# A change to a kernel

A Trainium2 kernel in Tile. Each change is traced through the code before it is run; then its result is given, and at the end why.

## The inputs

From the reference program:

~~~python
D_MODEL = 1024
BATCH = 1
SEQ = 2048
DEPTH = 1
HEAD_DIM = 64
M_HEADS = 4
M_WIDTH = M_HEADS * HEAD_DIM
M_CONV = 4
M_CHUNK = 64
M_NORM_EPS = 1e-6
R_HEADS = 4
R_WIDTH = R_HEADS * HEAD_DIM
R_DECAY_LORA = 32
R_AAA_LORA = 32
R_GATE_LORA = 64
R_LN_EPS = 64e-5
A_HEADS = 4
A_QK_DIM = HEAD_DIM
A_V_DIM = 2 * HEAD_DIM
A_WIDTH = A_HEADS * A_V_DIM
A_BLOCK = 128
A_NORM_EPS = 1e-5
MIX_WIDTH = M_WIDTH + R_WIDTH + A_WIDTH
D_FF = 4 * D_MODEL
NORM_EPS = 1e-6
M_SEGS = (M_WIDTH, M_WIDTH, M_WIDTH, M_WIDTH, M_HEADS, M_HEADS)
R_SEGS = (R_WIDTH, R_WIDTH, R_WIDTH, R_DECAY_LORA, R_AAA_LORA, R_GATE_LORA)
A_SEGS = (A_HEADS * 2 * A_QK_DIM, A_HEADS * 2 * A_QK_DIM, A_WIDTH)
M_PROJ = sum(M_SEGS)
R_PROJ = sum(R_SEGS)
A_PROJ = sum(A_SEGS)
IN_PROJ = M_PROJ + R_PROJ + A_PROJ
kernel_name = 'hybrid_mlstm_rwkv7_diffattn'
_first_inputs = setup_inputs
_narrow_inputs = setup_inputs
~~~

The reference program's inputs, by name, type and shape:

~~~text
x: float32 [1, 2048, 1024]
norm1_g: float32 [1, 1024]
w_in: float32 [1, 1024, 3464]
m_conv_w: float32 [1, 4, 512]
m_conv_b: float32 [1, 512]
m_b_i: float32 [1, 4]
m_b_f: float32 [1, 4]
m_norm_g: float32 [1, 256]
r_mu: float32 [1, 896]
r_w0: float32 [1, 256]
r_w_up: float32 [1, 32, 256]
r_a0: float32 [1, 256]
r_a_up: float32 [1, 32, 256]
r_g_up: float32 [1, 64, 256]
r_k_k: float32 [1, 256]
r_k_a: float32 [1, 256]
r_r_k: float32 [1, 4, 64]
r_ln_g: float32 [1, 256]
r_ln_b: float32 [1, 256]
a_lq1: float32 [1, 64]
a_lk1: float32 [1, 64]
a_lq2: float32 [1, 64]
a_lk2: float32 [1, 64]
a_norm_g: float32 [1, 512]
w_out: float32 [1, 1024, 1024]
norm2_g: float32 [1, 1024]
w_ff_up: float32 [1, 1024, 4096]
w_ff_down: float32 [1, 4096, 1024]
final_g: float32 [1024]
~~~

## The kernel

This version passes the check below. Parts that the changes do not touch are left out, as marked.

~~~python
import math
from contextlib import ExitStack
import numpy as np
import concourse.bass as bass
import concourse.tile as tile
from concourse import mybir
from concourse.masks import make_identity
from concourse._compat import with_exitstack
F32 = mybir.dt.float32
F32R = mybir.dt.float32r
BF16 = mybir.dt.bfloat16
I32 = mybir.dt.int32
# ... lines 13 to 17 left out
P = 128
S = 2048
D = 1024
FF = 4096
KT = 8
T = 512
# ... lines 24 to 26 left out
NPC = 2 * NC
# ... lines 28 to 34 left out
def load(nc, i, out, in_):
    (nc.sync if i % 2 == 0 else nc.scalar).dma_start(out, in_)
class Env:
    pass
# ... lines 39 to 45 left out
def consts(ctx, tc, e, vf, vg, lw, hb, tb, lq, cm):
    e.cp = ctx.enter_context(tc.tile_pool(name="const", bufs=1))
    e.vf = e.cp.tile([P, NV], F32, name="vf")
    with tc.high_priority():
        tc.nc.sync.dma_start(e.vf, vf)
    with tc.tile_pool(name="tmp0", bufs=1) as tp, Lane(tc, 90000):
        consts_(ctx, tc, e, tp, vg, lw, hb, tb, lq, cm)
def consts_(ctx, tc, e, tp, vg, lw, hb, tb, lq, cm):
    nc = tc.nc
    cp = e.cp
    def ct(name, shape, dt=F32):
        return cp.tile(shape, dt, name=name)
# ... lines 58 to 83 left out
    lqt = tp.tile([P, 4, 64], F32, name="lqt")
    nc.scalar.dma_start(lqt, lq.partition_broadcast(P))
    lt = tp.tile([P, 2, 64], F32, name="lamt")
    ls = tp.tile([P, 2], F32, name="lams")
# ... lines 88 to 91 left out
    nc.vector.tensor_tensor(e.nlam, ls[:, 1:2], ls[:, 0:1], ALU.subtract)
# ... lines 93 to 99 left out
    mkf = tp.tile([P, P], F32, name="amkf")
# ... lines 101 to 105 left out
def rsqrt(nc, e, y, x, t):
    nc.gpsimd.tensor_tensor(y, x, e.nhalf[:, 0:x.shape[-1]], ALU.pow)
# ... lines 108 to 110 left out
def bcast_rows(nc, e, dg, ps, col):
    n = col.shape[1]
    d3 = dg.rearrange("p (a b) -> p a b", a=n)
    nc.vector.tensor_tensor(d3, e.ident.unsqueeze(1).to_broadcast([P, n, P]), col.unsqueeze(2).to_broadcast([P, n, P]), ALU.mult)
    nc.tensor.matmul(ps, e.ones, dg, start=True, stop=True)
def norm(tc, e, sp, raw, pp, ptag, src, gofs, emit, w=T, order=range(KT)):
    nc = tc.nc
    n = w // P
    acc = sp.tile([P, T], F32, name="nacc", tag="nacc", bufs=1)[:, :w]
    for k in range(KT):
        if k == 0:
            nc.scalar.activation(acc, src[k], AF.Square)
        else:
            sq = raw()[:, :w]
            nc.scalar.activation(sq, src[k], AF.Square)
            nc.vector.tensor_tensor(acc, acc, sq, ALU.add)
    ps = pp.tile([P, T], F32, name="nps", tag=ptag)
    for tt in range(n):
        nc.tensor.matmul(ps[:, tt:tt + 1], acc[:, tt * P:(tt + 1) * P], e.ones[:, 0:1], start=True, stop=True)
# ... lines 130 to 132 left out
    ps = pp.tile([P, T], F32, name="nps", tag=ptag)[:, :w]
    bcast_rows(nc, e, raw()[:, :w], ps, sm[:, 1])
    nc.scalar.copy(acc, ps)
    for k in order:
        emit(k, src[k], e.vf[:, gofs + k:gofs + k + 1], acc)
def split(nc, hi, lo, src, lo_eng):
    nc.scalar.activation(hi, src, AF.Copy)
    lo_eng.tensor_tensor(lo, src, hi.bitcast(F32), ALU.subtract)
def mm3(nc, out, pairs):
    n = len(pairs)
    for i, (sh, sl, mh, ml) in enumerate(pairs):
# ... lines 144 to 146 left out
class Weights:
    def __init__(s, tc, e, wp, bufs=6, width=512):
        s.tc, s.e, s.wp, s.bufs, s.width = tc, e, wp, bufs, width
    def get(s, src, cols, kt=KT):
        tc, nc = s.tc, s.tc.nc
        w = kt * cols // 4
        kq = kt // 4
        parts = []
        with tc.high_priority():
            for q in range(4):
                raw = s.wp.tile([P, s.width], F32, name="wraw", tag="wraw", bufs=3)
                hi = s.wp.tile([P, s.width], F32R, name="whi", tag="whi", bufs=s.bufs)
                lo = s.wp.tile([P, s.width], F32R, name="wlo", tag="wlo", bufs=s.bufs)
                s.e.dq += 1
                if kq:
                    load(nc, s.e.dq, raw[:, 0:w].rearrange("p (k c) -> p k c", k=kq), src[:, q * kq:(q + 1) * kq, :])
                else:
                    load(nc, s.e.dq, raw[:, 0:w], src[:, q // 2, q % 2 * w:(q % 2 + 1) * w])
                split(nc, hi[:, 0:w], lo[:, 0:w], raw[:, 0:w], nc.gpsimd)
                parts.append((hi, lo))
        def f(k, c0, c1):
            q, o = (k // kq, k % kq * cols) if kq else (2 * k + c0 // w, -(c0 // w) * w)
            return tuple(t[:, o + c0:o + c1] for t in parts[q])
        return f
class Proj:
    def __init__(s, ctx, tc, e, xt, pools):
        s.tc, s.e, s.xt = tc, e, xt
        s.hhi, s.hlo, s.rst, s.rcol = {}, {}, {}, {}
        s.last = e.cp.tile([P, 5], F32, name="last")
        tc.nc.gpsimd.memset(s.last, 0.0)
# ... lines 177 to 180 left out
        s.hp = ctx.enter_context(tc.tile_pool(name="hp", bufs=1))
        s.w = Weights(tc, e, ctx.enter_context(tc.tile_pool(name="wp1", bufs=2)), 5, 528)
        s.xp = ctx.enter_context(tc.tile_pool(name="xp", bufs=2))
        s.pd = ctx.enter_context(tc.tile_pool(name="pd", bufs=2, space=PSUM))
        d, a, m, i, c, l = (s.pd, "pd"), *[(pools[k], k) for k in ("pa", "pm", "pi", "pc", "pl")]
        s.pn, s.more = (l, i), ((d, d, m, m), (a, c, d, d))
    def raw(s, half, c, k):
        x = s.xp.tile([P, T], F32, name="xk", tag="xk", bufs=3)
        load(s.tc.nc, k, x, s.xt[half * 2 + c, k])
        return x
    def first(s, wi, wg):
        with s.tc.using_default_side("right"), s.tc.tile_pool(name="x0", bufs=1) as x0:
            with s.tc.high_priority():
                xs = [[x0.tile([P, T], F32, name=f"x0_{c}{k}") for k in range(KT)] for c in range(2)]
                for c in range(2):
                    for k in range(KT):
                        s.tc.nc.sync.dma_start(xs[c][k], s.xt[c, k])
                for c in range(2):
                    s.scaled(0, c, lambda k: xs[c][k], lambda: x0.tile([P, T], F32, name="sq", tag="sq", bufs=8))
            s.evp = (x0, 8)
            with Lane(s.tc, 1000000):
                s.cols_r(wi, wg, range(2))
            s.evp = (s.ep, 3)
    def ev(s, name="ev", dt=F32, w=T):
        pool, bufs = s.evp
        return pool.tile([P, w], dt, name=name, tag="ev", bufs=bufs)
    def features(s, half, c, known):
        s.half, s.known = half, known
        hi = s.hp.tile([P, KT, T], F32R, name="hhi", tag=f"hhi{c}")
        lo = s.hp.tile([P, KT, T], F32R, name="hlo", tag=f"hlo{c}")
        s.hhi[c], s.hlo[c] = hi, lo
        s.rst[c] = s.xp.tile([P, T], F32, name="nrst", tag=f"nrst{c}", bufs=1)
        return hi, lo, s.rst[c]
    def scaled(s, half, c, src, sq):
        tc, e = s.tc, s.e
        nc = tc.nc
        hi, lo, acc = s.features(half, c, False)
        for k in range(KT):
            x, g = src(k), e.vf[:, V_N1 + k:V_N1 + k + 1]
            nc.scalar.activation(hi[:, k], x, AF.Copy, scale=g)
            nc.vector.scalar_tensor_tensor(lo[:, k], x, g, hi[:, k].bitcast(F32), ALU.mult, ALU.subtract)
        s.keep(half, c)
        s.rcol[c] = s.stats(half, c, src, acc, sq)
    def stats(s, half, c, src, acc, sq=None):
        tc, e = s.tc, s.e
        nc = tc.nc
        for k in range(KT):
            x = src(k)
            if k == 0:
                nc.scalar.activation(acc, x, AF.Square)
            else:
                y = sq() if sq else x
                nc.scalar.activation(y, x, AF.Square)
                nc.vector.tensor_tensor(acc, acc, y, ALU.add)
        pool, tag = s.pn[c if sq else 0]
        with Lane(tc, -10000) if sq else ExitStack():
            ps = pool.tile([P, T], F32, name="nps", tag=tag)
            for tt in range(4):
                nc.tensor.matmul(ps[:, tt:tt + 1], acc[:, tt * P:(tt + 1) * P], e.ones[:, 0:1], start=True, stop=True)
# ... lines 240 to 244 left out
            nc.scalar.copy(acc, ps)
            nc.sync.dma_start(e.rstd[half][c], acc[0:1])
        return sm[:, 1]
    def second(s):
        for c in range(2):
            acc = s.xp.tile([P, T], F32, name="nrs2", tag="nrs2", bufs=1)
            s.stats(1, c, lambda k: s.raw(1, c, k), acc)
# ... lines 252 to 254 left out
    def again(s, half, known):
        nc = s.tc.nc
        with s.tc.high_priority():
            for c in range(2):
                hi, lo, rst = s.features(half, c, known)
                if not known:
                    nc.sync.dma_start(rst, s.e.rstd[half][c].partition_broadcast(P))
                for q in range(4):
                    for t, d in ((hi, 0), (lo, 1)):
                        load(nc, q, t[:, 2 * q:2 * q + 2].bitcast(F32), s.e.feat[half][c][d][:, 2 * q:2 * q + 2])
    def start(s, half):
        nc = s.tc.nc
        with s.tc.high_priority():
            for c in range(2):
                hi, lo, rst = s.features(half, c, True)
                nc.sync.dma_start(rst, s.e.rstd[half][c].partition_broadcast(P))
                for k in range(KT):
                    x = s.raw(half, c, k)
                    nc.vector.scalar_tensor_tensor(x, x, s.e.vf[:, V_N1 + k:V_N1 + k + 1], rst, ALU.mult, ALU.mult)
                    split(nc, hi[:, k], lo[:, k], x, nc.vector if k % 2 else nc.gpsimd)
                s.keep(half, c)
    def feat(s, src, cols, out, pools=None):
        nc = s.tc.nc
        w = s.w.get(src, cols)
        for c in range(2):
            for j in range(0, cols, P):
                m = min(P, cols - j)
                pool, tag = (s.pd, "pd") if pools is None else pools[2 * c + j // P]
                ps = pool.tile([P, T], F32, name="pd", tag=tag)
                mm3(nc, ps[:m], [(*w(k, j, j + m), s.hhi[c][:, k], s.hlo[c][:, k]) for k in range(KT)])
                with s.tc.high_priority():
                    out(j // P, c, ps[:m])
    def token(s, src, dst, gates=None):
        nc = s.tc.nc
        m = 256 if gates is None else 264
        w = s.w.get(src, m)
        for tt in range(8):
# ... lines 292 to 294 left out
            with s.tc.high_priority():
# ... lines 296 to 298 left out
                if gates is not None:
# ... lines 300 to 306 left out
    def hilo(s, dsthi, dstlo):
        nc = s.tc.nc
        def f(j, c, ps):
# ... lines 310 to 316 left out
            nc.vector.tensor_tensor(l_, ps, h_.bitcast(F32), ALU.subtract)
# ... lines 318 to 320 left out
    def shift(s, i, c, ps, dst):
# ... lines 322 to 325 left out
        nc.gpsimd.tensor_copy(t[:, 0:1], s.last[:, i:i + 1])
# ... lines 327 to 331 left out
        nc.gpsimd.tensor_copy(s.last[:, i:i + 1], t[:, T:T + 1])
# ... lines 333 to 348 left out
    def cols_r(s, wi, wg, units):
# ... lines 350 to 353 left out
        for u in units:
            if u < 2:
                s.feat(wi[u], 256, out(u), None if half else s.more[u])
            elif u == 2:
# ... lines 358 to 386 left out
class Rwkv:
    def __init__(s, tc, e, rp, pa, pm, pi, pc):
        s.tc, s.e, s.rp, s.pp = tc, e, rp, dict(pa=pa, pm=pm, pi=pi, pc=pc)
        nc = tc.nc
        G = nc.gpsimd
# ... lines 392 to 408 left out
        for i in range(3):
            xe, xo = t(f"XE{i}", [P, 2, NC, 192]), t(f"XO{i}", [P, 2, NC, 192])
            for h2, x_ in enumerate((xe, xo)):
                b = HS[h2]
                G.tensor_copy(x_[b].rearrange("p a c x -> p (a c) x")[:, :, 128:192], e.ident[b, b].unsqueeze(1).to_broadcast([64, 2 * NC, 64]))
            s.X.append((xe, xo))
        s.n = 0
    def tl(s, name, shape, bufs=1, tag=None):
        return s.rp.tile(shape, F32, name=name, tag=tag or name, bufs=bufs)
    def ps(s, w=512, name="pm"):
        return s.pp[name].tile([P, 512], F32, name=name, tag=name)[:, 0:w]
    def prepare(s, g):
        tc, e, tl, ps = s.tc, s.e, s.tl, s.ps
        nc = tc.nc
        V, A, G, PE = nc.vector, nc.scalar, nc.gpsimd, nc.tensor
# ... lines 424 to 430 left out
        A.activation(lt[0:32], pm_[0:32, 4], AF.Tanh)
        V.tensor_copy(lt[32:64], pm_[32:64, 4])
        A.activation(lt[64:128], pm_[64:128, 4], AF.Tanh, scale=0.5)
        V.tensor_scalar(lt[64:128], lt[64:128], 0.5, 0.5, ALU.mult, ALU.add)
        sig, a = tl("rsig", [P, 2, n]), tl("ra", [P, 2, n], 2)
        for i, dst in enumerate((sig, a)):
# ... lines 437 to 440 left out
            for t in range(2):
                A.activation(dst[:, t], q[:, t * n:(t + 1) * n], AF.Tanh, bias=e.hw[:, 2 * i + t:2 * i + t + 1], scale=0.5)
# ... lines 443 to 446 left out
        for t in range(2):
            A.activation(sq[:, t], k_[:, t], AF.Square, scale=vf[:, V_KK + t:V_KK + t + 1])
# ... lines 449 to 467 left out
        A.activation(E1[:, :, :, 1:65], cum.rearrange("p a (c t) -> p a c t", c=NC), AF.Exp, scale=-EXPMH)
        A.activation(cum, cum, AF.Exp, scale=EXPMH)
        return dict(o=o, p=pm_, lt=lt, a=a, nkk=nkk, E0=cum, E1=E1)
    def scores(s, x):
        tc, e, tl, ps = s.tc, s.e, s.tl, s.ps
        nc = tc.nc
        V, A, G, PE = nc.vector, nc.scalar, nc.gpsimd, nc.tensor
# ... lines 475 to 482 left out
        for h2 in range(2):
            for w, (dst, of) in enumerate(((vr, 1), (vv, 0))):
                for t in range(2):
                    load(nc, w, dst[HS[1 - h2], t], e.rv[of + o:of + o + n, t * P + h2 * 64:t * P + h2 * 64 + 64].rearrange("(c s) i -> s c i", c=NC))
        G.tensor_tensor(vv, vv, vr, ALU.subtract)
# ... lines 488 to 495 left out
        A.copy(gt, q.rearrange("p (c t i) -> p t c i", c=NC, t=2))
# ... lines 497 to 505 left out
        t1 = nkk
        V.scalar_tensor_tensor(t1, nkk, -1.0, a, ALU.mult, ALU.mult)
        V.tensor_tensor(BK[HS[0], :, :, lo_], c4(t1)[HS[0]], E0c[HS[0]], ALU.mult)
        V.tensor_tensor(BK[HS[1], :, :, hi_], c4(t1)[HS[1]], E0c[HS[1]], ALU.mult)
# ... lines 510 to 522 left out
        for t in range(2):
# ... lines 524 to 527 left out
            for h2, X, TK, mk in ((0, XE, TE, s.mE), (1, XO, TO, s.mO)):
# ... lines 529 to 533 left out
                A.copy(TK[:, t], q[:, :, 128:192])
# ... lines 535 to 548 left out
    def invert(s, x):
        tc, e, tl, ps = s.tc, s.e, s.tl, s.ps
        nc = tc.nc
        V, A, G, PE = nc.vector, nc.scalar, nc.gpsimd, nc.tensor
# ... lines 553 to 574 left out
        for w, (src, dr, dst) in enumerate(((v16, vd, Vbd), (T16, td, Tbd))):
            load(nc, w, s.diag(dr), src)
            for h2 in range(2):
                load(nc, w, dst[HS[h2]], dr[h2, :, 0:4096].rearrange("c (s x) -> s c x", s=64))
# ... lines 579 to 597 left out
    def chain(s, x):
        tc, e, tl, ps = s.tc, s.e, s.tl, s.ps
        nc = tc.nc
        V, A, G, PE = nc.vector, nc.scalar, nc.gpsimd, nc.tensor
# ... lines 602 to 604 left out
        A.copy(GE[HS[1]], vv[HS[1]])
        V.tensor_copy(GO[HS[0]], vv[HS[0]])
        A.copy(UE[HS[1]], vv[HS[1]])
# ... lines 608 to 610 left out
        t2 = lambda x: x.rearrange("p (a b) -> p a b", a=2)
        V.tensor_copy(GE[HS[0], :, 0], ST[HS[0]])
        A.copy(GO[HS[1], :, 0], ST[HS[1]])
        for ch in range(NC):
# ... lines 615 to 623 left out
            V.tensor_copy(Z, t2(z))
# ... lines 625 to 627 left out
            V.tensor_copy(UE[HS[0], :, ch], t2(u[HS[0]]))
            A.copy(UO[HS[1], :, ch], t2(u[HS[1]]))
# ... lines 630 to 636 left out
            V.tensor_tensor(sn, t2(w), ST, ALU.add)
# ... lines 638 to 642 left out
            A.copy(Y[:, :, ch], t2(y))
        Yf = Y.rearrange("p a c b -> p (a c) b")
        st = tl("rst", [P, 4, NPC], 2)
        V.tensor_reduce(st[:, 0], Yf, AX.X, ALU.add)
        V.tensor_scalar(st[:, 0], st[:, 0], -1.0 / 64, None, ALU.mult)
        bc = lambda x: x.unsqueeze(2).to_broadcast([P, NPC, 64])
        V.tensor_tensor(Yf, Yf, bc(st[:, 0]), ALU.add)
        ysq = tl("rysq", [P, NPC, 64], tag="ryT")
        A.activation(ysq, Yf, AF.Square)
        V.tensor_reduce(st[:, 1], ysq, AX.X, ALU.add)
        V.tensor_scalar(st[:, 1], st[:, 1], 1.0 / 64, 64e-5, ALU.mult, ALU.add)
        rsqrt(nc, e, st[:, 2], st[:, 1], st[:, 3])
        V.tensor_tensor(Yf, Yf, bc(st[:, 2]), ALU.mult)
# ... lines 656 to 662 left out
    def post(s, x):
        tc, e, tl, ps = s.tc, s.e, s.tl, s.ps
# ... lines 665 to 672 left out
        for t in range(2):
            nc.scalar.copy(yT[:, :, t].rearrange("p h (c t) -> p c h t", c=NC),
# ... lines 675 to 677 left out
class Mlstm:
    def __init__(s, tc, e, mp, pm, p2):
        s.tc, s.e, s.mp, s.pm, s.p2 = tc, e, mp, pm, p2
    def tl(s, name, shape, bufs=1, tag=None):
        return s.mp.tile(shape, F32, name=name, tag=tag or name, bufs=bufs)
    def ps(s, w=512):
        return s.pm.tile([P, 512], F32, name="pl", tag="pl")[:, 0:w]
    def gates(s, half):
        tc, e = s.tc, s.e
        nc = tc.nc
        V, A, G, PE = nc.vector, nc.scalar, nc.gpsimd, nc.tensor
        t_ = lambda n, tag=None: s.tl(n, [32, P], tag=tag)
        gi, gf, z, z2, acc = t_("gi", "mdx"), t_("gf", "mo"), t_("gz", "mh"), t_("gz2", "mkw"), t_("gacc", "mva")
        q = s.ps(256)
        for i, g in enumerate((gi, gf)):
# ... lines 693 to 695 left out
        A.activation(z, z, AF.Exp)
# ... lines 697 to 700 left out
        V.tensor_scalar(acc, z2, 1.0 / 17, None, ALU.mult)
        for k in range(7, 0, -1):
            V.scalar_tensor_tensor(acc, acc, 1.0 / (2 * k + 1), z2, ALU.add, ALU.mult)
        V.scalar_tensor_tensor(acc, acc, 1.0, z, ALU.add, ALU.mult)
        V.tensor_scalar(acc, acc, -2.0, None, ALU.mult)
        V.scalar_tensor_tensor(gf, gf, 0.0, acc, ALU.min, ALU.add)
# ... lines 707 to 709 left out
        V.tensor_tensor(u, gi, b, ALU.subtract)
# ... lines 711 to 734 left out
        A.activation(rows[:, 1], s.Mt, AF.Exp, bias=mc[:, 0:1], scale=-1.0)
        V.tensor_tensor(rows[:, 2], b, s.Mt, ALU.add)
        A.activation(rows[:, 2], rows[:, 2], AF.Exp, scale=-1.0)
        A.activation(rows[:, 3], u, AF.Exp, bias=mc[:, 1:2])
        A.activation(mc[:, 2:3], mc[:, 0:1], AF.Exp, bias=mc[:, 1:2])
# ... lines 740 to 747 left out
    def run(s, half, ch):
        tc, e = s.tc, s.e
        nc = tc.nc
        V, A, G, PE = nc.vector, nc.scalar, nc.gpsimd, nc.tensor
        tl, ps = s.tl, s.ps
# ... lines 753 to 756 left out
        bc = lambda x, m: x.unsqueeze(2).to_broadcast([P, x.shape[1], m])
# ... lines 758 to 765 left out
        A.activation(ob, ob, AF.Tanh, scale=0.5)
# ... lines 767 to 772 left out
        G.affine_select(dx, dx, [[0, 4], [1, P]], ALU.is_ge, NEG, base=0, channel_multiplier=-1)
        A.activation(dx, dx, AF.Exp)
# ... lines 775 to 808 left out
        A.activation(sq, hm, AF.Square)
# ... lines 810 to 820 left out
        A.copy(yT.rearrange("p a n -> p (a n)"), q)
        nc.sync.dma_start(e.mixT[oo // T][0:256, oo % T:oo % T + n].rearrange("(t p) n -> p t n", p=P), yT)
class Attention:
    def __init__(s, ctx, tc, e):
        s.tc, s.e = tc, e
        s.kp = ctx.enter_context(tc.tile_pool(name="akv", bufs=1))
        s.sp = ctx.enter_context(tc.tile_pool(name="asb", bufs=2))
# ... lines 828 to 833 left out
    def run(s, ck):
        e, kp, sp, pS, pT, pO = s.e, s.kp, s.sp, s.pS, s.pT, s.pO
        nc = s.tc.nc
        V, A, G, PE = nc.vector, nc.scalar, nc.gpsimd, nc.tensor
# ... lines 838 to 840 left out
        for h in range(4):
            Kst, Q = [], []
            for c in range(2):
# ... lines 844 to 848 left out
                Kst.append(k)
                qq = []
                for w, src in enumerate((e.aqh, e.aql)):
                    t = kp.tile([P, T], F32R, name="Qd", tag=f"Qd{c}{w}")
                    nc.sync.dma_start(t[0:64].bitcast(F32), src[qhf][h][r, qo:qo + T])
                    nc.sync.dma_start(t[64:128].bitcast(F32), src[qhf][h][r, qo:qo + T])
                    qq.append(t)
                Q.append(qq)
# ... lines 857 to 862 left out
            for ii in range(4):
# ... lines 864 to 867 left out
                ks = list(range(0, n, T)) + [n]
# ... lines 869 to 871 left out
                for c in range(2):
                    E = sp.tile([P, S], F32, name="E", tag=f"E{c}", bufs=2 - c)
                    mb = sp.tile([P, 4], F32, name="mb", tag="mb")
                    for j in range(nb):
# ... lines 876 to 878 left out
                        last = j == nb - 1
                        PE.matmul(s_[:, :k1 - k0], Q[c][0][:, qs], Kst[c][:, k0:k1], start=True, stop=False)
                        PE.matmul(s_[:, :k1 - k0], Q[c][1][:, qs], Kst[c][:, k0:k1], start=False, stop=not last)
                        if last:
# ... lines 883 to 890 left out
                    A.activation(E[:, :n], E[:, :n], AF.Exp, bias=nm, accum_out=l)
                    Es.append(E)
                    ls.append(l)
# ... lines 894 to 899 left out
                for j in range((n + T - 1) // T):
# ... lines 901 to 905 left out
                    A.copy(pt[:, :w], t_[:, :w])
# ... lines 907 to 911 left out
                A.activation(sq, osb[:, ii], AF.Square, accum_out=ss[:, ii:ii + 1])
# ... lines 913 to 922 left out
            A.copy(ot, t_)
            nc.sync.dma_start(e.mixT[ck][512 + h * P:512 + (h + 1) * P], ot)
class Tail:
    def __init__(s, ctx, tc, e, xt, wo, wu, wd, out):
        s.tc, s.e, s.xt, s.wo, s.wu, s.wd, s.out = tc, e, xt, wo, wu, wd, out
# ... lines 928 to 932 left out
        s.hp = p(s.hctx, "th", bufs=10)
        s.ap = p(s.actx, "ta", bufs=2)
        s.pd = p(ctx, "pdt", bufs=2, space=PSUM)
        s.py = p(ctx, "pyt", bufs=2, space=PSUM)
    def slot(s, g, dt=F32):
        return (s.xp if g < 4 else s.xp2).tile([P, T], dt, name="x", tag=f"x{g}", bufs=4)
    def hl(s, pool=None):
        pool = pool or s.hp
        return (pool.tile([P, T], F32R, name="hh", tag="hh"), pool.tile([P, T], F32R, name="hl", tag="hl"))
    def raw(s):
        return s.np.tile([P, T], F32, name="traw", tag="traw", bufs=3)
    def load(s, c, pool=None):
        nc = s.tc.nc
        m = []
        for k in range(KT):
            r = s.raw()
            load(nc, k, r, s.e.mixT[c][k * P:(k + 1) * P])
            t = s.hl(pool)
            split(nc, t[0], t[1], r, nc.vector)
            m.append(t)
        return m
    def outproj(s, c, m, x2, g, pd=None, keep=None):
        nc = s.tc.nc
        for u in range(4):
            w = s.w.get(s.wo[u], 256)
            for j in range(2):
                d = 2 * u + j
                xr = s.raw()
                load(nc, d, xr, s.xt[c, d])
                ps = (pd or s.pd).tile([P, T], F32, name="pd", tag="pd")
                mm3(nc, ps, [(*w(k, j * P, (j + 1) * P), m[k][0], m[k][1]) for k in range(KT)])
                t = s.slot(g[d // 4])
                with s.tc.high_priority():
                    nc.vector.tensor_tensor(t, ps, xr, ALU.add)
                    if keep:
                        nc.sync.dma_start(keep[d], t)
                x2.append(t)
            yield u
    def hidden(s, x2):
        nc = s.tc.nc
        h2 = []
        def emit(k, src, g, rst):
            r = s.raw()
            nc.vector.scalar_tensor_tensor(r, src, g, rst, ALU.mult, ALU.mult)
            t = s.hl()
            split(nc, t[0], t[1], r, nc.vector if k % 2 else nc.gpsimd)
            h2.append(t)
        with s.tc.high_priority():
            norm(s.tc, s.e, s.np, s.raw, s.pd, "pd", x2, V_N2, emit)
        return h2
    def ffn(s, x2, h2):
# ... lines 984 to 986 left out
        def up(fb):
            w = s.w.get(s.wu[fb], 256)
            ah = s.ap.tile([P, 2, T], F32R, name="ah", tag="ah")
            al = s.ap.tile([P, 2, T], F32R, name="al", tag="al")
            for j in range(2):
                ps = s.pd.tile([P, T], F32, name="pd", tag="pd")
                mm3(nc, ps, [(*w(k, j * P, (j + 1) * P), h2[k][0], h2[k][1]) for k in range(KT)])
                with tc.high_priority():
                    r = s.raw()
                    nc.scalar.activation(r, ps, AF.Relu)
                    nc.scalar.activation(r, r, AF.Square)
                    split(nc, ah[:, j], al[:, j], r, nc.vector)
            acts[fb] = (ah, al)
        def down(fb):
            w = s.w.get(s.wd[fb], 1024, kt=2)
            ah, al = acts.pop(fb)
            for d in range(KT):
                ps = s.py.tile([P, T], F32, name="py", tag="py")
                mm3(nc, ps, [(*w(j, d * P, (d + 1) * P), ah[:, j], al[:, j]) for j in range(2)])
                with tc.high_priority():
                    nc.vector.tensor_tensor(x2[d], ps, x2[d], ALU.add)
        up(0)
        yield 0
        for fb in range(1, FB):
            up(fb)
            yield fb
            down(fb - 1)
        yield FB
        down(FB - 1)
    def final(s, c, x2, pool):
        nc = s.tc.nc
        def emit(k, src, g, rst):
            if k in pool:
                nc.scalar.activation(src, src, AF.Copy, scale=g)
                nc.gpsimd.tensor_tensor(src, src, rst, ALU.mult)
            else:
                nc.vector.scalar_tensor_tensor(src, src, g, rst, ALU.mult, ALU.mult)
            load(nc, k, s.out[c, :, k], src)
# ... lines 1025 to 1030 stand in the diff
    def bank(s, i):
        pool, tag = s.banks[i]
        return pool.tile([P, T], F32, name=tag, tag=tag)
    def prod(s, ps, sh, sl, mv, start):
        mm = s.tc.nc.tensor.matmul
        mm(ps, sh, mv[0], start=start, stop=False, skip_group_check=True)
        mm(ps, sh, mv[1], start=False, stop=False, skip_group_check=True)
        mm(ps, sl, mv[0], start=False, stop=True, skip_group_check=True)
    def rms(s, x):
        nc, tl = s.tc.nc, s.tl
        norm(s.tc, s.e, tl.np, tl.raw, tl.pd, "pd", x, V_N2,
             lambda k, src, g, rst: nc.vector.scalar_tensor_tensor(src, src, g, rst, ALU.mult, ALU.mult), order=(0, 4, 1, 5, 2, 6, 3, 7))
    def cut(s, x, pairs, engs):
        nc = s.tc.nc
# ... lines 1045 to 1057 stand in the diff
            s.rms(x3)
            b11, b21, b12, b22 = x2[:4], x2[4:], x3[:4], x3[4:]
            t2, t3, t1, t4 = [], [], [], []
# ... lines 1061 to 1218 stand in the diff
    nc = tc.nc
    e = Env()
    e.dq = 0
    consts(ctx, tc, e, vf, vg, lw, hb, tb, lq, cm)
    e.dp = ctx.enter_context(tc.tile_pool(name="scr", bufs=1, space=DRAM))
    def scr(name, shape):
        return e.dp.tile(shape, F32, name=name)
    def grid(name, m, shape):
        return [[scr(f"{name}{h}_{i}", shape) for i in range(m)] for h in range(2)]
    e.prT = scr("prT", [P, 5, S])
    e.rstd = [[scr(f"rstd{h}{c}", [1, T]) for c in range(2)] for h in range(2)]
    e.feat = [[scr(f"feat{h}{c}", [2, P, KT, T]) for c in range(2)] for h in range(2)]
    e.rv = scr("rv", [S + 1, 256])
    e.qkT = scr("qkT", [P, 4, S])
    e.rscr = [[scr(f"{n}{i}", [2, NPC, 4160]) for n in ("nd", "vd", "td")] for i in range(3)]
# ... lines 1234 to 1240 stand in the diff
    e.state = State(tc, keep)
    NG = HALF // RC
    mctx = ExitStack()
    lctx, actx = ExitStack(), ExitStack()
    with tc.using_default_side("right"):
        pa = mctx.enter_context(tc.tile_pool(name="pa", bufs=1, space=PSUM))
        pm = mctx.enter_context(tc.tile_pool(name="pm", bufs=2, space=PSUM))
        pc = mctx.enter_context(tc.tile_pool(name="pc", bufs=1, space=PSUM))
        pi = mctx.enter_context(tc.tile_pool(name="pi", bufs=1, space=PSUM))
        pl = mctx.enter_context(tc.tile_pool(name="pl", bufs=1, space=PSUM))
    pr = Proj(lctx, tc, e, xt, dict(pa=pa, pm=pm, pi=pi, pc=pc, pl=pl))
    pr.first(wi, wg)
    with tc.using_default_side("right"), tc.tile_pool(name="zp", bufs=1) as zp:
        z = zp.tile([P, 260], F32, name="z")
        nc.gpsimd.memset(z, 0.0)
        for i in range(3):
            for x in e.rscr[i][1:]:
                nc.sync.dma_start(x.rearrange("h c x -> (h c x)").rearrange("(p y) -> p y", p=P), z)
        nc.sync.dma_start(e.rv[0:1], z[0:1, 0:256])
    with tc.using_default_side("right"):
        rp = mctx.enter_context(tc.tile_pool(name="rp", bufs=1))
        mp = mctx.enter_context(tc.tile_pool(name="mp", bufs=1))
    rw = Rwkv(tc, e, rp, pa, pm, pi, pc)
    ml = Mlstm(tc, e, mp, pl, pa)
    xs = {}
    tc.cur_priority = 1000000
    pr.cols_r(wi, wg, range(2, 4))
    pr.second()
    pr.cols_m(wi, wm)
    at = lambda it, k: Lane(tc, 100000 + it * 2000 + k * 300)
    for it in range(2 * NG + 5):
# ... lines 1272 to 1275 left out
        if it >= 5:
            with at(it, 5):
                rw.post(xs.pop(it - 5))
        if it < 2 * NG:
            with at(it, 3):
                xs[it] = rw.prepare(it)
        if 0 <= it - 3 < 2 * NG:
            with at(it, 0):
                rw.chain(xs[it - 3])
        if 0 <= it - 2 < 2 * NG:
            with at(it, 1):
                rw.invert(xs[it - 2])
        if 0 <= it - 1 < 2 * NG:
            with at(it, 2):
                rw.scores(xs[it - 1])
# ... lines 1291 to 1295 left out
    pr.again(0, False)
    pr.cols_a(wi)
    mctx.close()
    with tc.using_default_side("right"):
        attn = Attention(actx, tc, e)
    for c in range(2):
        attn.run(c)
    pr.again(1, True)
    pr.cols_a(wi)
    lctx.close()
    for c in range(2, 4):
        attn.run(c)
    if dbg is not None:
        for c in range(4):
            nc.sync.dma_start(dbg["mixT"][:, c * T:(c + 1) * T], e.mixT[c])
    if upto < 3:
        actx.close()
        return
    tl = Tail(ctx, tc, e, xt, wo, wu, wd, out)
    x0, x1, x2, x3 = [], [], [], []
    for _ in tl.outproj(0, tl.load(0), x0, (0, 1)):
        pass
    h0 = tl.hidden(x0)
    for fb in tl.ffn(x0, h0):
        if fb == 15:
            m1 = tl.load(1)
        if fb == 16:
            for _ in tl.outproj(1, m1, x1, (2, 3)):
                pass
            h1 = tl.hidden(x1)
    rctx = ExitStack()
# ... lines 1327 to 1333 stand in the diff
                wr = ctx.enter_context(tc.tile_pool(name="wr", bufs=1))
# ... lines 1335 to 1354 stand in the diff
    wr2 = ctx.enter_context(tc.tile_pool(name="wr2", bufs=1))
    ap = ctx.enter_context(tc.tile_pool(name="acc", bufs=1))
    with tc.using_default_side("right"):
        ar = ctx.enter_context(tc.tile_pool(name="au", bufs=5))
    wn.down(ap, ar, wr2)
def layout(inputs):
    f = {k: np.asarray(v) for k, v in inputs.items()}
    c = np.ascontiguousarray
    xt = c(f["x"][0].T.reshape(KT, P, 4, T).transpose(2, 0, 1, 3))
    w = f["w_in"][0]
    MQ, MV, MI, R0, A0 = 0, 512, 1024, 1032, 1032 + 896
    def unit(cols):
        return cols.reshape(KT, P, -1).transpose(1, 0, 2)
    us = [w[:, R0 + 256 * i:R0 + 256 * (i + 1)] for i in range(3)]
    us += [w[:, MQ + 256 * i:MQ + 256 * (i + 1)] for i in range(3)]
    us += [w[:, A0 + 256 * i:A0 + 256 * (i + 1)] for i in range(6)]
    wi = c(np.stack([unit(u) for u in us]))
    wg = c(unit(w[:, R0 + 768:R0 + 896]))
    wm = c(unit(w[:, MQ + 768:MI + 8]))
    wo = c(np.stack([unit(f["w_out"][0][:, 256 * i:256 * (i + 1)]) for i in range(4)]))
    wu = c(np.stack([unit(f["w_ff_up"][0][:, 256 * i:256 * (i + 1)]) for i in range(16)]))
    wd = c(f["w_ff_down"][0].reshape(16, 2, P, D).transpose(0, 2, 1, 3))
    def fcol(v):
        return v.reshape(-1, P).T
    vf = c(np.concatenate([
        fcol(f["norm1_g"][0]), fcol(f["norm2_g"][0]), fcol(f["final_g"]), fcol(f["r_mu"][0]), fcol(f["r_w0"][0]),
        fcol(f["r_a0"][0]), fcol(f["r_k_k"][0]), fcol(f["r_k_a"][0]), fcol(f["r_r_k"][0].reshape(-1)),
        fcol(f["m_conv_w"][0].reshape(-1)), fcol(f["m_conv_b"][0])], axis=1))
    vg = c(np.repeat(np.stack([f["m_b_i"][0], f["m_b_f"][0]], axis=1), 8, axis=0))
    gu = f["r_g_up"][0].reshape(64, 2, 2, 64).transpose(0, 2, 1, 3).reshape(64, 256)
    lw = c(np.concatenate([f["r_w_up"][0], f["r_a_up"][0], gu]))
# ... lines 1386 to 1394 left out
    return dict(xt=xt, wi=wi, wg=wg, wm=wm, wo=wo, wu=wu, wd=wd, vf=vf, vg=vg, lw=lw, hb=hb, tb=tb, lq=lq, cm=cm)
def kernel(**inputs):
# ... lines 1397 to 1402 left out
    for name, a in arrs.items():
        arrays[f"in_{name}"] = a
        args.append(nc.dram_tensor(f"in_{name}", a.shape, mybir.dt.from_np(a.dtype), kind="ExternalInput").ap())
    args.append(nc.dram_tensor("out_0", (4, P, KT, T), F32, kind="ExternalOutput").ap())
# ... lines 1407 to 1411 left out
~~~

## The check

Each version is built for the chip and then run in the instruction-level simulator with its race detector on. The run must end, and the outputs must be finite and agree with the reference within bounds. A version can fail by a data race, a semaphore race, a deadlock, NaN or inf, wrong values, a read of memory that it has not written, or a refusal by the build. The simulator fills memory that was never written with NaN and refuses most reads of bytes that still belong to an earlier tile. Tile gives a tile its slot at its first write; tiles of one tag take their slots in the order in which the code first writes them, while other ready work may be reordered; a deadlock over slots is found when the kernel is built.

## Change 1, to the kernel above

~~~diff
--- before.py
+++ after.py
@@ -1025,6 +1025,8 @@
         with s.tc.high_priority():
             norm(s.tc, s.e, s.np, s.raw, s.pd, "pd", x2, V_FG, emit)
 class Wino:
+    NEW = (0, 1, 4)
+    BANK = (0, 1, 0, 1, 2, 1, 2)
     def __init__(s, tl, wr, pq):
         s.tl, s.tc, s.e, s.wr = tl, tl.tc, tl.e, wr
         s.banks = [(tl.pd, "pd"), (tl.py, "py"), (pq[0], "pd"), (pq[1], "pd")]
@@ -1045,13 +1047,13 @@
         for i, (t, p) in enumerate(zip(x, pairs)):
             split(nc, p[0], p[1], t, engs[i % len(engs)])
         return pairs
-    def first(s, x2, hp):
+    def first(s, x2):
         nc = s.tc.nc
         with s.tc.high_priority():
             s.rms(x2)
-            s.b11 = s.cut(x2[:4], [s.tl.hl(hp) for _ in range(4)], (nc.vector, nc.gpsimd))
-            s.b21 = s.cut(x2[4:], [s.tl.hl(hp) for _ in range(4)], (nc.vector, nc.gpsimd))
-    def second(s, x2, x3, tp):
+            s.b11 = s.cut(x2[:4], [s.tl.hl() for _ in range(4)], (nc.vector, nc.gpsimd))
+            s.b21 = s.cut(x2[4:], [s.tl.hl() for _ in range(4)], (nc.vector, nc.gpsimd))
+    def second(s, x2, x3, hp, tp):
         nc, tl = s.tc.nc, s.tl
         V, G = nc.vector, nc.gpsimd
         with s.tc.high_priority():
@@ -1061,158 +1063,153 @@
             for k in range(4):
                 G.tensor_tensor(b12[k], b22[k], b12[k], ALU.subtract)
                 V.tensor_tensor(b11[k], b12[k], b11[k], ALU.add)
-                t2 += s.cut(b11[k:k + 1], [tl.hl()], (V,))
+                t2 += s.cut(b11[k:k + 1], [tl.hl(hp)], (V,))
             for k in range(4):
-                t3 += s.cut(b12[k:k + 1], [tl.hl()], (G, V))
+                t3 += s.cut(b12[k:k + 1], [tl.hl(hp)], (G, V))
+            for k in range(4):
+                G.tensor_tensor(b21[k], b21[k], b11[k], ALU.subtract)
+                t4 += s.cut(b21[k:k + 1], [tl.hl(tp)], (V,))
             for k in range(4):
                 V.tensor_tensor(b12[k], b22[k], b11[k], ALU.subtract)
                 t1 += s.cut(b12[k:k + 1], [(tl.slot(2, F32R), tl.slot(3, F32R))], (V,))
-            for k in range(4):
-                G.tensor_tensor(b21[k], b21[k], b11[k], ALU.subtract)
-                t4 += s.cut(b21[k:k + 1], [tl.hl(tp)], (V,))
             c22 = s.cut(b22, [tl.hl(), tl.hl()] + [(tl.slot(1, F32R), tl.slot(1, F32R)) for _ in range(2)], (G, V))
-        s.ops = [s.b11, s.b21, t2, t3, t1, t4, c22]
-    def factors(s, ring, bufs, a, eng):
-        nc = s.tc.nc
-        def new():
-            return ring.tile([P, 1024], F32, name="wr", tag="wr", bufs=bufs)
-        def ld(x):
-            t = new()
-            s.e.dq += 1
-            load(nc, s.e.dq, t.rearrange("p (k c) -> p k c", k=x.shape[1]), x)
-            return t
-        a11 = ld(a[0])
+        s.ops = [s.b11, t2, s.b21, t3, t1, t4, c22]
+    def blocks(s, ring, bufs, a):
+        r = []
+        for i in (0, 2, 3, None, 1):
+            t = ring.tile([P, 1024], F32, name="wr", tag="wr", bufs=bufs)
+            r.append(t)
+            if i is not None:
+                s.e.dq += 1
+                load(s.tc.nc, s.e.dq, t.rearrange("p (k c) -> p k c", k=a[i].shape[1]), a[i])
+        return r
+    def factors(s, v, engs):
+        a11, s3, a22, s2, a12 = v
         yield a11
-        a12 = ld(a[1])
+        engs[0].tensor_tensor(s3, a11, s3, ALU.subtract)
+        engs[1].tensor_tensor(s2, a22, s3, ALU.subtract)
+        yield s2
         yield a12
-        s3, a22 = ld(a[2]), ld(a[3])
-        s2 = new()
-        eng.tensor_tensor(s3, a11, s3, ALU.subtract)
-        eng.tensor_tensor(s2, a22, s3, ALU.subtract)
-        yield s2
         yield s3
         s1, s4 = s3, s2
-        eng.tensor_tensor(s1, s2, a11, ALU.add)
-        eng.tensor_tensor(s4, a12, s2, ALU.subtract)
+        engs[1].tensor_tensor(s1, s2, a11, ALU.add)
+        engs[0].tensor_tensor(s4, a12, s2, ALU.subtract)
         yield s1
         yield a22
         yield s4
-    def unit(s, x, eng, shape):
+    def unit(s, x, eng, kt=0):
         wp = s.tl.w.wp
         hi = wp.tile([P, T], F32R, name="whi", tag="whi", bufs=6)
         lo = wp.tile([P, T], F32R, name="wlo", tag="wlo", bufs=6)
-        h3, l3 = [t.rearrange("p (k c) -> p k c", k=shape) if shape else t for t in (hi, lo)]
+        h3, l3 = [t.rearrange("p (k c) -> p k c", k=kt) if kt else t for t in (hi, lo)]
         split(s.tc.nc, h3, l3, x, eng)
         return hi, lo
     def up(s):
         tc, nc, tl, e = s.tc, s.tc.nc, s.tl, s.e
         V, A = nc.vector, nc.scalar
         for fb in range(8):
-            f = s.factors(s.wr, 6, [tl.wu[fb + 8 * m][:, 4 * k:4 * k + 4] for m in range(2) for k in range(2)], V)
-            ps = [[None] * 3 for _ in range(2)]
-            c1, u2, u3 = [[None] * 2 for _ in range(3)]
-            def put(m, c, x, r):
-                A.activation(r, x, AF.Relu)
-                A.activation(r, r, AF.Square)
-                nc.sync.dma_start(e.act[c][m], r)
-            for p in range(7):
-                b = (0, 0, 1, 1, 2, 1, 2)[p]
-                new = p in (0, 2, 4)
-                with tc.high_priority():
-                    w = next(f).rearrange("p (k c) -> p k c", k=4)
-                    w = [s.unit(w[:, :, q * P:(q + 1) * P], nc.gpsimd, 4) for q in range(2)]
-                for q in range(2):
-                    if new:
-                        ps[q][b] = s.bank(1 + b)
-                    o = ps[q][b]
+            with tc.high_priority():
+                w = s.blocks(s.wr, 6, [tl.wu[fb + 8 * m][:, 4 * k:4 * k + 4] for m in range(2) for k in range(2)])
+            for q in range(2):
+                f = s.factors([t.rearrange("p (k c) -> p k c", k=4)[:, :, q * P:(q + 1) * P] for t in w], (V, V))
+                ps, b = [None] * 3, {}
+                m = 2 * fb + q
+                def relu2(p, x, r):
+                    A.activation(r, x, AF.Relu)
+                    A.activation(r, r, AF.Square)
+                    b[p] = r
+                def put(p, x):
+                    nc.sync.dma_start(e.act[p][m], x)
+                for p in range(7):
+                    with tc.high_priority():
+                        h, l = s.unit(next(f), nc.gpsimd, 4)
+                    if p in s.NEW:
+                        ps[s.BANK[p]] = s.bank(1 + s.BANK[p])
+                    o = ps[s.BANK[p]]
                     for k in range(4):
-                        s.prod(o, w[q][0][:, k * P:(k + 1) * P], w[q][1][:, k * P:(k + 1) * P], s.ops[p][k], new and k == 0)
-                    m = 2 * fb + q
+                        s.prod(o, h[:, k * P:(k + 1) * P], l[:, k * P:(k + 1) * P], s.ops[p][k], p in s.NEW and k == 0)
                     with tc.high_priority():
                         if p == 0:
-                            c1[q] = tl.slot(0)
-                            A.copy(c1[q], o)
-                        elif p in (2, 3):
-                            t = tl.slot(4)
-                            V.tensor_tensor(t, o, c1[q], ALU.add)
-                            (u2 if p == 2 else u3)[q] = t
+                            c1 = tl.slot(0)
+                            A.copy(c1, o)
+                        elif p == 1:
+                            u2 = tl.slot(0)
+                            V.tensor_tensor(u2, o, c1, ALU.add)
+                        elif p == 2:
+                            relu2(0, o, tl.slot(4))
+                            put(0, b[0])
+                        elif p == 3:
+                            u3 = tl.slot(4)
+                            V.tensor_tensor(u3, o, c1, ALU.add)
                         else:
                             r = tl.slot(5)
-                            if p == 1:
-                                put(m, 0, o, r)
-                            else:
-                                V.tensor_tensor(r, o, {4: u3, 5: c1, 6: u2}[p][q], ALU.add)
-                                put(m + 16 * (p != 6), p != 5, r, r)
+                            V.tensor_tensor(r, o, {4: u3, 5: c1, 6: u2}[p], ALU.add)
+                            relu2(p, r, r)
+                            if p < 6:
+                                put({4: 6, 5: 2}[p], r)
+                with tc.high_priority():
+                    b11, b22, b21, b12 = b[0], b[4], b[5], b[6]
+                    t1 = tl.raw()
+                    V.tensor_tensor(b12, b22, b12, ALU.subtract)
+                    put(3, b12)
+                    V.tensor_tensor(b11, b12, b11, ALU.add)
+                    put(1, b11)
+                    V.tensor_tensor(t1, b22, b11, ALU.subtract)
+                    put(4, t1)
+                    V.tensor_tensor(b21, b21, b11, ALU.subtract)
+                    put(5, b21)
     def down(s, ap, ar, wr2):
         tc, nc, tl, e = s.tc, s.tc.nc, s.tl, s.e
         V, A, G = nc.vector, nc.scalar, nc.gpsimd
-        grp = [0, 2, 3, 4, 5]
+        n = 0
         acc = [[ap.tile([P, T], F32, name="acc", tag=f"a{p}{q}") if p < 6 else tl.slot(1) for q in range(4)] for p in range(7)]
         with tc.high_priority():
-            for p, c, d in ((1, 0, 0), (5, 0, 4), (6, 1, 0)):
+            for p, c, d in ((2, 0, 0), (5, 0, 4), (6, 1, 0)):
                 for q in range(4):
                     load(nc, q, acc[p][q], e.x2d[c][d + q])
-        def features(st):
-            def ld(g, c, m):
-                x = [tl.slot(g) for _ in range(4)]
-                for k in range(4):
-                    load(nc, k, x[k], e.act[c][m + k])
-                return x
-            g = grp
-            m = 4 * st
-            b11 = ld(g[0], 0, m)
-            yield b11
-            b12, b22, b21 = ld(g[1], 1, m), ld(g[2], 1, m + 16), ld(g[3], 0, m + 16)
-            grp[:] = [g[4], g[1], g[3], g[0], g[2]]
-            yield b21
+        def four(src):
+            nonlocal n
+            g = (2, 3, 0, 4, 5)[n % 5]
+            n += 1
+            x = [tl.slot(g) for _ in range(4)]
             for k in range(4):
-                V.tensor_tensor(b12[k], b22[k], b12[k], ALU.subtract)
-                V.tensor_tensor(b11[k], b12[k], b11[k], ALU.add)
-            yield b11
-            yield b12
-            for k in range(4):
-                V.tensor_tensor(b12[k], b22[k], b11[k], ALU.subtract)
-            yield b12
-            for k in range(4):
-                V.tensor_tensor(b11[k], b21[k], b11[k], ALU.subtract)
-            yield b11
-            yield b22
+                load(nc, k, x[k], src[k])
+            return x
         for st in range(4):
             last = st == 3
-            x = features(st)
-            f = [s.factors(r, n, [tl.wd[2 * st + i + 8 * k][:, :, T * m:T * m + T] for m in range(2) for k in range(2)], G)
-                 for i, (r, n) in enumerate(((s.wr, 6), (wr2, 5)))]
+            with tc.high_priority():
+                f = [s.factors(s.blocks(r, b, [tl.wd[2 * st + i + 8 * k][:, :, T * m:T * m + T] for m in range(2) for k in range(2)]), (G, V))
+                     for i, (r, b) in enumerate(((s.wr, 6), (wr2, 5)))]
+            ps = {}
             for p in range(7):
                 with tc.high_priority():
-                    xs, ws = next(x), [next(i) for i in f]
-                ps = [s.bank(q) for q in range(4)]
+                    x, ws = four(e.act[p][4 * st:4 * st + 4]), [next(i) for i in f]
+                set_ = s.BANK[p] % 2
+                if p in s.NEW:
+                    ps[set_] = [s.bank(q) for q in range(4)]
+                o = ps[set_]
                 for k in range(4):
                     with tc.high_priority():
-                        w = s.unit(ws[k // 2][:, k % 2 * T:k % 2 * T + T], G, 0)
+                        w = s.unit(ws[k // 2][:, k % 2 * T:k % 2 * T + T], G)
                         b = (ar.tile([P, T], F32R, name="uh", tag="uh"), ar.tile([P, T], F32R, name="ul", tag="ul"))
-                        split(nc, b[0], b[1], xs[k], V)
+                        split(nc, b[0], b[1], x[k], V)
                     for q in range(4):
-                        s.prod(ps[q], w[0][:, q * P:(q + 1) * P], w[1][:, q * P:(q + 1) * P], b, k == 0)
+                        s.prod(o[q], w[0][:, q * P:(q + 1) * P], w[1][:, q * P:(q + 1) * P], b, p in s.NEW and k == 0)
                 with tc.high_priority():
                     if last and p == 0:
-                        x22 = [tl.slot(grp[4]) for _ in range(4)]
-                        for q in range(4):
-                            load(nc, q, x22[q], e.x2d[1][4 + q])
+                        x22 = four(e.x2d[1][4:])
                     for q in range(4):
-                        a = acc[p][q]
-                        if st == 0 and p in (0, 2, 3, 4):
-                            A.copy(a, ps[q])
+                        a = [t[q] for t in acc]
+                        if st == 0 and p in (0, 1, 3, 4):
+                            A.copy(a[p], o[q])
                             continue
+                        V.tensor_tensor(a[p], o[q], a[p], ALU.add)
                         if last:
-                            for i in {1: (0,), 2: (0,), 3: (2,), 5: (3,), 6: (2, 4)}.get(p, ()):
-                                G.tensor_tensor(a, a, acc[i][q], ALU.add)
-                            if p == 4:
-                                G.tensor_tensor(x22[q], x22[q], acc[3][q], ALU.add)
-                        V.tensor_tensor(a, ps[q], a, ALU.add)
-                        if last and p == 4:
-                            V.tensor_tensor(x22[q], x22[q], a, ALU.add)
+                            for y, z, eng in {0: ((x22[q], a[0], G), (a[5], a[0], G)), 1: ((a[1], a[0], V), (a[6], a[1], G)),
+                                              3: ((x22[q], a[3], V),), 4: ((x22[q], a[4], V),)}.get(p, ()):
+                                eng.tensor_tensor(y, y, z, ALU.add)
                 if last and p == 5:
-                    tl.final(2, acc[1] + acc[5], range(8))
+                    tl.final(2, acc[2] + acc[5], (1, 4, 7))
         tl.final(3, acc[6] + x22, (2, 4, 7))
 @with_exitstack
 def tile_hybrid_layer(ctx: ExitStack, tc: tile.TileContext, xt, wi, wg, wm, wo, wu, wd, vf, vg, lw, hb, tb, lq, cm, out, dbg=None, upto=9):
@@ -1234,7 +1231,7 @@
     e.mvo = [scr(f"mvo{h}", [HALF, 512]) for h in range(2)]
     e.aqh, e.aql, e.akh, e.akl = [grid(n, 4, [P, HALF]) for n in ("aqh", "aql", "akh", "akl")]
     e.av = [scr(f"av{h}", [HALF, 512]) for h in range(2)]
-    e.act = [[scr(f"act{c}_{m}", [P, T]) for m in range(FF // P)] for c in range(2)]
+    e.act = [[scr(f"act{c}_{m}", [P, T]) for m in range(FF // P // 2)] for c in range(7)]
     e.x2d = [[scr(f"x2d{c}_{d}", [P, T]) for d in range(KT)] for c in range(2)]
     e.mixT = [scr(f"mixT{c}", [D, T]) for c in range(4)]
     keep = ctx.enter_context(tc.tile_pool(name="keep", bufs=1))
@@ -1327,7 +1324,7 @@
     for fb in tl.ffn(x1, h1):
         if fb == 0:
             tl.final(0, x0, (2, 5))
-        if fb == 12:
+        if fb == 8:
             actx.close()
             with tc.using_default_side("right"):
                 pq = [ctx.enter_context(tc.tile_pool(name=f"pq{i}", bufs=2, space=PSUM)) for i in range(2)]
@@ -1335,20 +1332,21 @@
                 tl.xp2 = ctx.enter_context(tc.tile_pool(name="tx2", bufs=1))
                 hp2 = rctx.enter_context(tc.tile_pool(name="th2", bufs=8))
             op = tl.outproj(2, tl.load(2, hp2), x2, (0, 1), pq[0], e.x2d[0])
+        if 8 < fb < 12:
+            next(op)
+        if fb == 12:
+            list(op)
+            wn = Wino(tl, wr, pq)
+            wn.first(x2)
+            op = tl.outproj(3, tl.load(3, hp2), x3, (4, 5), pq[1], e.x2d[1])
         if 12 < fb < 15:
             next(op)
         if fb == 15:
             list(op)
-            wn = Wino(tl, wr, pq)
-            wn.first(x2, hp2)
-            m3 = tl.load(3)
-        if fb == 16:
-            for _ in tl.outproj(3, m3, x3, (4, 5), None, e.x2d[1]):
-                pass
     tl.final(1, x1, (2, 5))
     tl.actx.close()
     tp = tl.hctx.enter_context(tc.tile_pool(name="tp", bufs=4))
-    wn.second(x2, x3, tp)
+    wn.second(x2, x3, hp2, tp)
     wn.up()
     tl.hctx.close()
     rctx.close()
~~~

### Trace

1. Hunks in order.
 - `Wino` gains `NEW = (0, 1, 4)` and `BANK = (0, 1, 0, 1, 2, 1, 2)`.
 - `first` takes its 8 pairs from `tl.hl()` (pool `th`, 10 bufs) instead of `hp2`.
 - `second` puts t2 and t3 in `hp2` and moves t4 before t1; `s.ops` becomes b11, t2, b21, t3, t1, t4, c22.
 - `blocks` allocates five `wr` tiles; `factors` works on views and yields a11, s2, a12, s3, s1, a22, s4.
 - `up` loops over q outside p, uses PSUM `bank(1 + BANK[p])` and slot tags x0, x4, x5, and stores seven operand planes to `e.act[p][m]`.
 - `down` uses two PSUM sets, accumulators `acc[0..6]`, and `four`, which cycles slot groups.
 - `e.act` becomes 7 planes of 16.
 - The driver opens `pq`, `wr`, `xp2` and `hp2` at fb 8, runs outproj 2 at fb 9 to 12, then `first` and outproj 3.

2. Algebra of `second` and `factors`. b12 becomes b22-b12 (t3), b11 becomes t3+b11 (t2), b21 becomes b21-t2 (t4), and the second b12 write is b22-t2 (t1). Weights: s3 = a11-a21, s2 = a22-s3, s1 = s2+a11, s4 = a12-s2. `blocks` returns blocks 0, 2, 3, empty, 1, which unpack as `a11, s3, a22, s2, a12`. The empty tile s2 is written by `engs[1].tensor_tensor(s2, a22, s3, ...)` before it is yielded. The pairing with `s.ops` is right for all seven products.

3. `up` banks. p0 starts bank 0 with a11·b11, and `A.copy(c1, o)` takes it. p1 starts bank 1, p2 adds a12·b21 to bank 0, and p3 adds to bank 1. p4 starts bank 2, p5 adds to bank 1, p6 adds to bank 2. Could a start clear another open group's bits? The Trainium skill's PSUM page limits the clear to the 2 KiB bank of the output, and each [P, 512] fp32 tile is one whole bank. So C11 = bank 0, C22 = bank 2 + u3, C21 = bank 1 + c1, and C12 = bank 2 + u2 are correct.

4. `up` slots for each q: c1 and u2 take two of x0's 4; u3 and b[0] take two of x4; b[4], b[5] and b[6] take three of x5. Their earlier owners (x2's first half, x3's halves) die in `second`. x5 has only one spare tile for the next q, but the next q's second r waits merely for this q's final stores. The stored planes are 0:b11, 1:t2, 2:b21, 3:t3, 4:t1, 5:t4, 6:b22. The in-place updates overwrite b[6], b[0] and b[5] after `put(0, b[0])`; that write-after-read against the DMA is tracked by tile access. All seven planes at m = 0..15 are written before `down` reads them.

5. `first` at fb 12: is there a slot cycle in `th`? h1 holds 8 of 10, so pairs 3 to 8 wait for h1 to be released by `up(15)`. Do up(13) to up(15) need anything that `first` holds back? They use `wraw`, `whi`, `wlo`, `ah`, `al`, `traw` and `pd`; the cuts take none of these, and `rms` finishes before the cuts. Other ready work may proceed, so h1 does get released. c22's two `hl()` then make 8+2 = 10. No cycle here.

6. `down` PSUM sets: `BANK[p] % 2` gives 0,1,0,1,0,1,0. p0 and p1 open the two slots of each of the four tags; p4 opens set 0 again after p2 has been read. At the last p5, `final(2)` needs `pd`: set 0 still holds one buffer for p6, and set 1's buffer is free after p5's adds. That closes.

7. `down` sums. acc[2], acc[5] and acc[6] start from residuals; p 0, 1, 3, 4 are copied at st 0. At st 3: p0 adds a0 to x22 and a5; p1 makes a1 = U2 and adds it to a6; p3 and p4 add a3 and a4 to x22. C11, C21, C12 and C22 all come out right. `x22` is defined at p0 before the dict names it.

8. `down` slot groups by hand. `g = (2, 3, 0, 4, 5)[n % 5]`, with `tl.slot(g)` having bufs=4 and four tiles taken per call, so one call fills a whole tag.
 - st 0: n = 0..6, groups 2,3,0,4,5,2,3. Each group comes back five calls later, after its x has been split and freed.
 - st 1: n = 7..13, and st 2: n = 14..20, likewise.
 - st 3: p0 has n = 21, group 3. Then `x22 = four(e.x2d[1][4:])` has n = 22, and 22 % 5 = 2, so group 0.
 - p1 n = 23 group 4; p2 n = 24 group 5; p3 n = 25 group 2; p4 n = 26 group 3; p5 n = 27, and 27 % 5 = 2, so group 0 again.

9. Is x22 dead by p5? It is the C22 accumulator, updated at p0, p3 and p4, and its last use is `tl.final(3, acc[6] + x22, (2, 4, 7))`, after the p loop. All four buffers of tag x0 are therefore held until that final's output DMAs. p5's four loads need four buffers of x0.

10. Can `final(3)` run without p5, so that the scheduler could go around? It normalises acc[6], whose last add is `V.tensor_tensor(a[p], o[q], a[p], ALU.add)` at p6. p6 needs its own `uh`/`ul` tiles. Tiles of that tag are first written in code order, and p5's four are written by `split(nc, b[0], b[1], x[k], V)` from the x that has no slot. p6's splits stand behind them.

 Independently, `whi` has 6 buffers. p5's four units stay held until p5's matmuls run, leaving two for the four that p6 needs.

11. The cycle is: p5's loads wait for x22's release; x22's release waits for `final(3)`; `final(3)` waits for p6; p6 waits for p5's tiles; those wait for p5's loads. The removed version rotated five groups through `grp` and took x22 from `tl.slot(grp[4])`, the group that no later last-stage load used; the modular counter keeps no such reservation.

12. Could another owner free x0? Groups below 4 come from `s.xp`, tag `x{g}`, and nothing else in x0 is live at that time: c1 and u2 ended with `up`. So exactly four buffers exist and x22 has all four. No printed line enlarges the tag.

13. Ranking: values, banks and orders in `up` and `down` close. The slot cycle at st 3, p5 does not depend on timing, since it follows from counts and code order. It would be found while the kernel is built, before any simulated value. The forecast is a deadlock over slots of tag x0.

Verdict before the run: it deadlocks (chance of passing: 4 in 100).

### Result

The version deadlocked.

~~~text
DeadlockException: Deadlock detected!
Tile x_30135 (needed by I-30139, InstDMACopy from kernel.py::36) is waiting for a slot of tag 'x0' of pool 'tx' (bufs=4); all of that tag's slots are held by x_29715, x_29716, x_29717, x_29718.
Tile whi_30333 (needed by I-30335, InstActivation from kernel.py::139) is waiting for a slot of tag 'whi' (without tag= or offset=, a tile's tag is its name) of pool 'tw' (bufs=6); all of that tag's slots are held by whi_30143, whi_30163, whi_30183, whi_30203, whi_30293, whi_30313.
If the tiles on a line above must be live at the same time, raise bufs= for their tag or give some of them another tag.
  line 1405, in kernel: with _tile.TileContext(nc, **TC_KW) as tc:
~~~

## Trying a fix

Steps 8 to 11 found this fault: `x22`, at n = 22, holds all four buffers of tag `x0`, and p5 at n = 27 asks for that tag again, hence x_30135. Its `whi` line is p5's four units plus two of p6's. The rotation must drop the accumulator's group.

~~~diff
--- before.py
+++ after.py
@@ -1162,5 +1162,5 @@
         tc, nc, tl, e = s.tc, s.tc.nc, s.tl, s.e
         V, A, G = nc.vector, nc.scalar, nc.gpsimd
-        n = 0
+        groups = [2, 3, 0, 4, 5]
         acc = [[ap.tile([P, T], F32, name="acc", tag=f"a{p}{q}") if p < 6 else tl.slot(1) for q in range(4)] for p in range(7)]
         with tc.high_priority():
@@ -1169,7 +1169,6 @@
                     load(nc, q, acc[p][q], e.x2d[c][d + q])
         def four(src):
-            nonlocal n
-            g = (2, 3, 0, 4, 5)[n % 5]
-            n += 1
+            g = groups.pop(0)
+            groups.append(g)
             x = [tl.slot(g) for _ in range(4)]
             for k in range(4):
@@ -1199,4 +1198,5 @@
                     if last and p == 0:
                         x22 = four(e.x2d[1][4:])
+                        groups.pop()
                     for q in range(4):
                         a = [t[q] for t in acc]
~~~

The order up to `x22` is unchanged. After it, the list holds 4, 5, 2, 3, so p1 to p6 take 4, 5, 2, 3, 4, 5. The tiles that p5 and p6 reuse are those of p1 and p2, already split, and no later load asks for `x0`. No memory is added. The remaining risk is a fault that the build's stop hid: `final(2)` beside p6's PSUM set, a race, or a wrong value; the sums recount correctly. Chance of passing: 85 in 100.

The patched version passed the check.

The run confirms that every slot wait now ends and that the sums agree with the reference; the patched version was not run on a chip. The patch cures the fault and keeps the change. From p1 of the last stage four groups rotate instead of five, so a group returns one load sooner and that much loading ahead is given up. Four buffers of `x22`'s own in pool `acc` would serve too, if memory allows.

## Why change 1 failed

The deciding rule is that a tile keeps its slot until its last use, as the build's list of holders shows, and that a later tile of the tag waits when all of that tag's slots are held. Before the change, the last stage loaded its operands from `grp[0]` to `grp[3]`, and `tl.slot(grp[4])` gave `x22` the group left over. The modular counter moves to the next group at each load and drops that reservation.

On a chip. The build stops while the instructions are being ordered, so no program exists and nothing reaches a chip.

The trace in hindsight. Steps 8 to 11 decided it, and they hold: the count of calls, the lifetime of `x22` up to `final(3)`, and the wait of p6 on p5. The failing run also bears out step 12, and the forecast of a deadlock over tag `x0` came true. The closings of steps 5 and 6 are supported by the patched version, which keeps those lines and passed. No second fault showed.

To carry over. When slot groups are chosen by a running counter, list every later call up to the last use of any tile that is held across calls. If such a call lands on a tag whose buffers are all held, it waits, and this is a deadlock when the release of those buffers depends in turn on that call.
